# A change to a kernel

A Trainium2 kernel in raw Bass. Each change is traced through the code before it is run; then its result is given, and at the end why.

## The inputs

From the reference program:

~~~python
D_MODEL = 2048
BATCH = 1
SEQ = 256
DEPTH = 2
GRID_W = 64
CTX_LEN = 256
ROPE_THETA = 10000.0
Q_BLOCK = 128
LN_EPS = 1e-6
RMS_EPS = 1e-6
A_HEADS = 8
A_Q_LORA = 768
A_KV_LORA = 512
A_NOPE = 128
A_ROPE = 64
A_V = 128
A_SCALE = (A_NOPE + A_ROPE) ** -0.5
B_HEADS = 8
B_KV_HEADS = 2
B_GROUP = B_HEADS // B_KV_HEADS
B_HEAD_DIM = 128
B_SCALE = B_HEAD_DIM ** -0.5
A_WIDTH = A_HEADS * A_V
B_WIDTH = B_HEADS * B_HEAD_DIM
ATTN_WIDTH = A_WIDTH + B_WIDTH
ATTN_IN = A_Q_LORA + A_KV_LORA + A_ROPE + B_WIDTH + 2 * B_KV_HEADS * B_HEAD_DIM + ATTN_WIDTH
C_EXPAND = 2
C_WIDTH = C_EXPAND * D_MODEL
C_GROUPS = 16
C_GROUP_DIM = C_WIDTH // C_GROUPS
N_EVEN = (DEPTH + 1) // 2
N_ODD = DEPTH // 2
DEEPNORM_ALPHA = (2.0 * DEPTH) ** 0.25
DEEPNORM_BETA = (8.0 * DEPTH) ** -0.25
DEPTH_2 = 1
MIX_WIDTH = D_MODEL
HEAD_DIM = 128
DELTA_WIDTH = MIX_WIDTH // 2
N_DELTA_HEADS = DELTA_WIDTH // HEAD_DIM
DILATED_WIDTH = MIX_WIDTH - DELTA_WIDTH
N_BRANCH = 3
ATTN_BLOCK = 128
def setup_inputs(seed=0):
    out = dict(first_inputs(seed))
    for name, value in second_inputs(seed + 1).items():
        if name != "x":
            out[name + "_2"] = value
    return out
def setup_inputs(seed=0):
    import zlib
    import numpy as np
    out = dict(_drawn_inputs(seed))
    spreads = {}
    factors = {'ctx': 8.0,
     'c_ctx': 4.612,
     'ada_b': 8.0,
     'w_in_attn': 2.682,
     'wq_b': 8.0,
     'q_lora_norm': 8.0,
     'kv_lora_norm': 8.0,
     'wkv_b': 3.773,
     'q_norm_b': 8.0,
     'k_norm_b': 8.0,
     'norm_mix_w_2': 3.936,
     'delta_norm_w_2': 6.729,
     'norm_ffn_w_2': 11.956,
     'norm_final_w_2': 7.927}
    for name, (base, spread) in spreads.items():
        noise = np.random.default_rng([zlib.crc32(name.encode()), seed]).standard_normal(out[name].shape)
        drawn = base * np.exp(spread * noise) if base else spread * noise
        out[name] = __import__('jax').numpy.asarray(drawn.astype(out[name].dtype))
    for name, factor in factors.items():
        out[name] = (out[name] * factor).astype(out[name].dtype)
    return out
~~~

## The kernel

This version passes the check below. Parts that the changes do not touch are left out, as marked.

~~~python
from contextlib import ExitStack
import math
import numpy as np
import concourse.bass as bass
from concourse import mybir
F32 = mybir.dt.float32
F32R = mybir.dt.float32r
I32 = mybir.dt.int32
ALU = mybir.AluOpType
ACT = mybir.ActivationFunctionType
AX = mybir.AxisListType
D = 2048
KT = 16
T = 256
UNIT = 2048
SLOTS = 4
HIGH = 3
A_SCALE = (128 + 64) ** -0.5
B_SCALE = 128 ** -0.5
POOL = 53100
KEEP = 9312
ALPHA = 4.0 ** 0.25
EPS = 1e-6
# ... lines 24 to 27 left out
MAGIC = 12582912.0
PI = float(np.nextafter(np.float32(math.pi), np.float32(0.0)))
def axial(rot):
    r, col = np.meshgrid(np.arange(T // 64), np.arange(64), indexing="ij")
    r = r.reshape(-1).astype(np.float32)
    col = col.reshape(-1).astype(np.float32)
    n = rot // 4
    inv = np.power(np.float32(10000.0), -np.arange(n, dtype=np.float32) / np.float32(n)).astype(np.float32)
    ang = np.concatenate([r[:, None] * inv, col[:, None] * inv], axis=-1).astype(np.float32)
    ang = np.repeat(ang, 2, axis=1).T.astype(np.float64)
    return np.cos(ang).astype(np.float32), np.sin(ang).astype(np.float32)
def blocks(parts):
    cols, at, n = {}, [], 0
    for name, a in parts:
        a = np.asarray(a, np.float32)
        full = np.zeros((128, a.shape[1]), np.float32)
        full[:a.shape[0]] = a
        cols[name] = (n, a.shape[1])
        at.append(full)
        n += a.shape[1]
    return cols, np.ascontiguousarray(np.concatenate(at, axis=1))
# ... lines 49 to 95 left out
    def matmul(self, *a, **k):
        return ("matmul", a, k)
    def transpose(self, *a, **k):
        return ("transpose", a, k)
    def copy(self, *a, **k):
        return ("copy", a, k)
    def mul(self, *a, **k):
        return ("mul", a, k)
    def activation(self, *a, **k):
        return ("activation", a, k)
    def tensor_copy(self, *a, **k):
        return ("tensor_copy", a, k)
    def tensor_tensor(self, *a, **k):
        return ("tensor_tensor", a, k)
    def tensor_scalar(self, *a, **k):
        return ("tensor_scalar", a, k)
    def scalar_tensor_tensor(self, *a, **k):
        return ("scalar_tensor_tensor", a, k)
    def tensor_reduce(self, *a, **k):
        return ("tensor_reduce", a, k)
    def reciprocal(self, *a, **k):
        return ("reciprocal", a, k)
    def bn_stats(self, *a, **k):
        return ("bn_stats", a, k)
    def bn_aggr(self, *a, **k):
        return ("bn_aggr", a, k)
    def memset(self, *a, **k):
        return ("memset", a, k)
    def dma_start(self, *a, **k):
        return ("dma_start", a, k)
    def wait_ge(self, *a, **k):
        return ("wait_ge", a, k)
NOTED = Noted()
# ... lines 129 to 161 left out
class Queue:
    def __init__(self, sem):
        self.sem, self.n, self.ops, self.seen, self.held = sem, 0, [], {}, []
    def waits(self, deps):
# ... lines 166 to 180 left out
    def __call__(self, fn, *deps):
        self.n += 1
        self.ops.append((self.waits(deps), fn(NOTED), self.sem, 1))
        return (self.sem, self.n)
    def quiet(self, fn, *deps):
        self.ops.append((self.waits(deps), fn(NOTED), None, 0))
    def dma(self, fn, sem, *deps):
        self.ops.append((self.waits(deps), fn(NOTED), sem, 16))
    def hold(self, *deps):
        self.held = self.held + list(deps)
    def last(self):
        return (self.sem, self.n)
    def play(self, eng):
        for need, call, sem, k in self.ops:
            for s, v in need:
                eng.wait_ge(s, v)
            ins = issue(eng, *call)
            if sem is not None:
                ins.then_inc(sem, k)
def program(nc, a, out, cmaps):
    with ExitStack() as ctx:
        made = {}
        def sem(name):
            if name not in made:
                made[name] = ctx.enter_context(nc.semaphore(name))
            return made[name]
        base = -(-nc.sbuf_base // 32) * 32
        ctx.enter_context(nc.sbuf_tensor("slab", [128, POOL], F32))
        pieces = {}
        def piece(at, n, dt):
            if (at, n, dt) not in pieces:
                name = f"{'r' if dt == F32R else 'f'}_{at}_{n}"
                pieces[(at, n, dt)] = nc.alloc_sbuf_tensor_at(name, [128, n], dt, offset=base + 4 * at)
            return pieces[(at, n, dt)]
        banks = [ctx.enter_context(nc.psum_tensor(f"bank{i}", [128, 512], F32)) for i in range(8)]
        _, wanted = emit(a, out, cmaps, sem, piece, banks, None)
        (SP, PE, AC, DV, PO), _ = emit(a, out, cmaps, sem, piece, banks, wanted)
        block = ctx.enter_context(nc.Block())
        @block.sync
        def _(eng):
            SP.play(eng)
        @block.tensor
        def _(eng):
            PE.play(eng)
        @block.scalar
        def _(eng):
            AC.play(eng)
        @block.vector
        def _(eng):
            DV.play(eng)
        @block.gpsimd
        def _(eng):
            PO.play(eng)
def emit(a, out, cmaps, sem, piece, banks, wanted):
    if True:
        SP, PE, AC, DV, PO = (Queue(sem(n)) for n in ("s_sp", "s_pe", "s_act", "s_dve", "s_pool"))
        ring_sem = [sem(f"s_ring{i}") for i in range(SLOTS)]
        def shaped(v, dims):
            if len(dims) == 2:
                return v.rearrange("p (a b) -> p a b", a=dims[0])
            if len(dims) == 3:
                return v.rearrange("p (a b c) -> p a b c", a=dims[0], b=dims[1])
            return v
        class Region:
            def __init__(self, base, size):
                self.base, self.size, self.at = base, size, 0
            def place(self, *dims):
                n = int(np.prod(dims))
                o = self.base + self.at
                self.at += -(-n // 8) * 8
                assert self.at <= self.size, (self.at, self.size)
                return shaped(piece(o, n, F32)[:, :], dims), shaped(piece(o, n, F32R)[:, :], dims)
            def take(self, *dims):
                return self.place(*dims)[0]
        W = Region(0, UNIT * (SLOTS + HIGH))
        raw = [W.place(UNIT) for _ in range(SLOTS)]
        high = [W.place(UNIT) for _ in range(HIGH)]
        K = Region(W.size, KEEP)
        R = Region(W.size + KEEP, POOL - KEEP - W.size)
        spare = [(i, []) for i in range(8)]
        def bank():
            assert spare, "no bank has been given back"
            return spare.pop(0)
        def give(b, *readers):
            spare.append((b, list(readers)))
# ... lines 266 to 270 left out
        def load(n, w, k0, k, segs):
            s = n % SLOTS
            width = sum(c for _, c in segs)
            view = raw[s][0][:, 0:k * width].rearrange("p (k c) -> p k c", k=k)
            off = 0
            for c0, cw in segs:
                src = w[k0 * 128:(k0 + k) * 128, c0:c0 + cw].rearrange("(k p) c -> p k c", p=128)
                SP.dma(lambda e: e.dma_start(view[:, :, off:off + cw], src), ring_sem[s], slot_free[s])
                slot_count[s] += 16
                off += cw
            loaded[n] = (ring_sem[s], slot_count[s])
        def halve(n, k, width):
            x = k * width
            w = raw[n % SLOTS][0][:, 0:x]
            lo = raw[n % SLOTS][1][:, 0:x]
            hi = high[n % HIGH][1][:, 0:x]
            t = AC(lambda e: e.copy(hi, w), loaded[n], high_free[n % HIGH])
            halves[n] = DV(lambda e: e.tensor_tensor(lo, w, hi.bitcast(F32), ALU.subtract), t)
        def next_unit(w, k0, k, segs, split):
            n = len(needed)
            needed.append((w, k0, k, segs, split))
            plan = needed if wanted is None else wanted
            for j in range(n, min(n + SLOTS, len(plan))):
                if j not in loaded:
                    load(j, *plan[j][0:4])
            for j in range(n, min(n + HIGH, len(plan))):
                if plan[j][4] and j not in halves:
                    halve(j, plan[j][2], sum(c for _, c in plan[j][3]))
            return n
        def free_unit(n, *tokens):
            slot_free[n % SLOTS] = list(tokens)
            if needed[n][4]:
                high_free[n % HIGH] = list(tokens)
        def mm(o, lhsT, rhs, start, stop, *deps, mark=False):
            f = lambda e: e.matmul(o, lhsT, rhs, start=start, stop=stop, skip_group_check=True)
            if mark:
                return PE(f, *deps)
            PE.quiet(f, *deps)
        def turn_over(o, src, idn, *deps, mark=False):
            f = lambda e: e.transpose(o, src, idn)
            if mark:
                return PE(f, *deps)
            PE.quiet(f, *deps)
        later, due = [], []
        def advance():
            now, due[:] = list(due), list(later)
            later[:] = []
            for f in now:
                f()
        def settle():
            advance()
            advance()
        fill, side, filled, every = [], [], [0], [2, 1]
        def filler():
            if fill:
                fill.pop(0)()
        def step_aside():
            if side:
                side.pop(0)()
        def linear(w, kts, segs, outs, operands, split=False):
            advance()
            width = sum(c for _, c in segs)
            per = min(kts, UNIT // width)
            n = -(-kts // per)
            cuts = [kts * i // n for i in range(n + 1)]
# ... lines 336 to 343 left out
            for g in range(n):
                k = cuts[g + 1] - cuts[g]
                u = next_unit(w, cuts[g], k, segs, split)
                cut = lambda v: v[:, 0:k * width].rearrange("p (k c) -> p k c", k=k)
                here = halves[u] if split else loaded[u]
                for kt in range(cuts[g], cuts[g + 1]):
                    for q, ((b, free), members) in enumerate(groups):
                        for x, (i, o) in enumerate(members):
# ... lines 352 to 354 left out
                            if split:
                                hi = cut(high[u % HIGH][1])[:, kt - cuts[g], :]
                                lo = cut(raw[u % SLOTS][1])[:, kt - cuts[g], :]
                                for y, (l, r, extra) in enumerate((operands(kt, i, hi, 0), operands(kt, i, hi, 1),
                                                                   operands(kt, i, lo, 0))):
                                    tok = mm(o, l, r, first and y == 0, last and y == 2, here, free, extra,
                                             mark=mark and y == 2)
                            else:
                                l, r, extra = operands(kt, i, cut(raw[u % SLOTS][0])[:, kt - cuts[g], :])
                                tok = mm(o, l, r, first, last, here, free, extra, mark=mark)
# ... lines 365 to 367 left out
                filled[0] += 1
                if filled[0] % every[0] == 0:
                    filler()
                if filled[0] % every[1] == 0:
                    step_aside()
            return [(b, [o for _, o in members], ready[q]) for q, ((b, _), members) in enumerate(groups)]
        b4 = lambda v: v.unsqueeze(1).to_broadcast([128, 4, 128])
        c4 = lambda v: v.unsqueeze(2).to_broadcast([128, 4, 128])
        v4 = lambda v: v.rearrange("p (a b) -> p a b", a=4)
        s_const = sem("s_const")
        n_const = [0]
        def const(name, region, *deps):
            cols, width = cmaps[name]
            v = region.take(width)
            AC.dma(lambda e: e.dma_start(v, a["const_" + name]), s_const, *deps)
            n_const[0] += 16
            named = {k: v[:, c:c + n] for k, (c, n) in cols.items()}
            named["all"] = v
            return named, (s_const, n_const[0])
        C, c_ready = const("base", K)
        ident, ones, mean = C["ident"], C["ones"], C["mean"]
        eps = C["eps"]
        rows = {}
        plan = [("ada_b", a["ada_b"], 96), ("ln_g", a["ln_g"], 32), ("ln_b", a["ln_b"], 32),
                ("q_lora", a["q_lora_norm"], 6), ("kv_lora", a["kv_lora_norm"], 4),
                ("qn", a["q_norm_b"], 1), ("kn", a["k_norm_b"], 1), ("mix", a["norm_mix_w_2"], 16),
                ("dn", a["delta_norm_w_2"], 1), ("ffn", a["norm_ffn_w_2"], 16), ("fin", a["norm_final_w_2"], 16),
                ("c", a["c"], 16), ("c_ctx", a["c_ctx"], 16), ("conv", a["conv_qkv_w_2"], 120),
                ("fconv", a["conv_ffn_w_2"], 264)]
        total = sum(n for _, _, n in plan)
        nv = -(-total // 128)
        hall = R.take(KT, 512)
        vrow = R.take(nv, 128)
        col = K.take(nv * 128)
        s_vec = sem("s_vec")
        at, nvec = 0, 0
        for name, src, n in plan:
            if len(src.shape) == 1:
                flat = src.rearrange("(m p) -> m p", p=128)
            elif len(src.shape) == 2:
                flat = src.rearrange("a (m p) -> (a m) p", p=128)
            else:
                flat = src.rearrange("z a (m p) -> (z a m) p", p=128)
            rows[name] = at
            done = 0
            while done < n:
                k = min(n - done, 128 - at % 128)
                AC.dma(lambda e, d=vrow[at % 128:at % 128 + k, at // 128, :], s_=flat[done:done + k, :]:
                       e.dma_start(d, s_), s_vec)
                nvec += 16
                at += k
                done += k
        vec_in = (s_vec, nvec)
        def V(name, i=0, n=1):
            return col[:, rows[name] + i:rows[name] + i + n]
        xt = R.take(2, D)
        ct = R.take(2, D)
        s_x = sem("s_x")
        for t in range(2):
            SP.dma(lambda e, t=t: e.dma_start(ct[:, t, :], a["ctx"][0, t * 128:(t + 1) * 128, :]), s_x)
            SP.dma(lambda e, t=t: e.dma_start(xt[:, t, :], a["x"][0, t * 128:(t + 1) * 128, :]), s_x)
        x_in = (s_x, 64)
        b, free = bank()
        vt = []
        for i in range(nv):
            if i == 4:
                b2, free2 = bank()
            bb = banks[b if i < 4 else b2]
            k = min(128, total - 128 * i)
            vt.append(turn_over(bb[:, 128 * (i % 4):128 * (i % 4) + k], vrow[0:k, i, :], ident[0:k, 0:k],
                                vec_in, c_ready, free if i < 4 else free2, mark=True))
        e0 = AC(lambda e: e.copy(col[:, 0:512], banks[b][:, :]), vt[3])
        e1 = AC(lambda e: e.copy(col[:, 512:total], banks[b2][:, 0:total - 512]), vt[-1])
        give(b, e0)
        give(b2, e1)
        cols_in = [e0, e1]
        cv = K.take(16, 2)
        sc0 = AC(lambda e: e.activation(cv[:, :, 0], V("c", 0, 16), ACT.Silu), cols_in)
        sc1 = AC(lambda e: e.activation(cv[:, :, 1], V("c_ctx", 0, 16), ACT.Silu), cols_in)
        mod = [K.take(48, 2), K.take(48, 2)]
        mod_done = {}
        state_at = K.at
        acc = [K.take(512) for _ in range(2)]
        acc_free = [[], []]
        def on_vector(j, w, kt, first, dep, chain):
            s = cv[:, kt, j[1]:j[1] + 1]
            o = acc[j[0]]
            if first:
                return DV(lambda e: e.tensor_scalar(o, w, s, None, ALU.mult), dep, acc_free[j[0]], sc0, sc1)
            return DV(lambda e: e.scalar_tensor_tensor(o, w, s, o, ALU.mult, ALU.add), dep, chain)
        def ada_end(layer, blk, n, b, tok):
            src = banks[b][:, 0:4 * n].rearrange("p (m n) -> p m n", n=n)
            bias = V("ada_b", 48 * layer + 4 * blk, 4).unsqueeze(2).to_broadcast([128, 4, n])
            m = mod[layer][:, 4 * blk:4 * blk + 4, 0:n]
            t = DV(lambda e: e.tensor_tensor(m, src, bias, ALU.add), tok, cols_in)
            give(b, t)
            if 4 <= blk < 8:
                t = DV(lambda e: e.tensor_scalar(m, m, 1.0, None, ALU.add), t)
            mod_done[(layer, blk)] = t
        mrow = R.take(512)
        def ada_both(blk):
            b, free = bank()
            o = banks[b][0:2, :]
            ts = [None, None]
            for g in range(4):
                u = next_unit(a["ada_w"][0], 4 * g, 4, [(blk * 512, 512)], False)
                w = raw[u % SLOTS][0].rearrange("p (k c) -> p k c", k=4)
                for kt in range(3):
                    tok = mm(o, cv[:, 4 * g + kt, :], w[:, kt, :], g + kt == 0, False, loaded[u], free, sc0, sc1, mark=(kt == 2))
                for j in range(2):
                    ts[j] = on_vector((j, j), w[:, 3, :], 4 * g + 3, g == 0, loaded[u], ts[j])
                free_unit(u, tok, ts[1])
            def end():
                for j in range(2):
                    tok = mm(o, C["pick"][:, 8 * j:8 * j + 2], acc[j][:, :], False, j == 1, ts[j], c_ready, mark=True)
                    acc_free[j] = [tok]
                t = AC(lambda e: e.copy(mrow[0:2, :], o), tok, mrow_free)
                give(b, t)
                b2, free2 = bank()
                for i in range(4):
                    tok = turn_over(banks[b2][:, 2 * i:2 * i + 2], mrow[0:2, i * 128:(i + 1) * 128], ident[0:2, 0:2], t, free2,
                                    mark=(i == 3))
                mrow_free[:] = [tok]
                ada_end(0, blk, 2, b2, tok)
            return end
        mrow_free = []
        nacc, pending = [0], [None, None]
        def finish(j):
            if pending[j] is not None:
                f, pending[j] = pending[j], None
                f()
        def ada_later(layer, blk):
            state = {}
            def step(g):
                if g == 0:
                    state["j"] = nacc[0] % 2
                    nacc[0] += 1
                    state["t"] = None
                    finish(state["j"])
                j = state["j"]
                u = next_unit(a["ada_w"][layer], 4 * g, 4, [(blk * 512, 512)], False)
                w = raw[u % SLOTS][0].rearrange("p (k c) -> p k c", k=4)
                for kt in range(4):
                    state["t"] = on_vector((j, 0), w[:, kt, :], 4 * g + kt, g + kt == 0, loaded[u], state["t"])
                free_unit(u, state["t"])
                if g == 3:
                    pending[j] = lambda: end(j, state["t"])
                    later.append(lambda: finish(j))
            def end(j, t):
                b, free = bank()
                for i in range(4):
                    tok = mm(banks[b][:, i:i + 1], acc[j][:, i * 128:(i + 1) * 128], ones[:, 0:1], i == 0, True, t, free,
                             mark=(i == 3))
                acc_free[j] = [tok]
                ada_end(layer, blk, 1, b, tok)
            return [lambda g=g: step(g) for g in range(4)]
        X = K.take(KT, T)
# ... lines 525 to 528 left out
        xT = []
        srcs = [ct[:, 0, :], ct[:, 1, :], xt[:, 0, :], xt[:, 1, :]]
        for tt in (2, 3):
            for g in range(4):
                b, free = bank()
                for j in range(4):
                    tok = turn_over(banks[b][:, j * 128:(j + 1) * 128], srcs[tt][:, (4 * g + j) * 128:(4 * g + j + 1) * 128],
                                    ident, x_in, c_ready, free, mark=(j == 3))
                t = AC(lambda e, b=b, g=g, tt=tt: e.mul(
                    X[:, 4 * g:4 * g + 4, (tt - 2) * 128:(tt - 1) * 128],
# ... lines 539 to 541 left out
        for tt in range(4):
            for g in range(4):
                t = DV(lambda e, tt=tt, g=g: e.bn_stats(st[:, tt, g, :], srcs[tt][:, g * 512:(g + 1) * 512]), x_in)
            t = DV(lambda e, tt=tt: e.bn_aggr(mv[:, tt, :], st[:, tt, :, :]), t)
            t = AC(lambda e, tt=tt: e.activation(rs[:, tt, :], mv[:, tt, 1:2], ACT.Sqrt, bias=eps), t, c_ready)
            t = DV(lambda e, tt=tt: e.reciprocal(rs[:, tt, :], rs[:, tt, :]), t)
            t = DV(lambda e, tt=tt: e.tensor_scalar(srcs[tt], srcs[tt], mv[:, tt, 0:1], rs[:, tt, :],
                                                    ALU.subtract, ALU.mult), t, PE.last())
            normed.append(t)
        xhat = []
        for tt in range(4):
            for g in range(4):
                b, free = bank()
                for j in range(4):
                    tok = turn_over(banks[b][:, j * 128:(j + 1) * 128], srcs[tt][:, (4 * g + j) * 128:(4 * g + j + 1) * 128],
                                    ident, normed[tt], free, mark=(j == 3))
                f = lambda e, b=b, g=g, tt=tt: e.tensor_copy(
                    hall[:, 4 * g:4 * g + 4, tt * 128:(tt + 1) * 128], banks[b][:, :].rearrange("p (a b) -> p a b", a=4))
                t = DV(f, tok)
                give(b, t)
                xhat.append(t)
        for blk in range(8):
            ada_both(blk)()
        for layer, blk in [(0, i) for i in range(8, 12)] + [(1, i) for i in range(12)]:
            fill += ada_later(layer, blk)
        def modulate(kt):
            q = []
            for j, (lo, hi) in ((1, (0, 256)), (0, (256, 512))):
                v = hall[:, kt, lo:hi]
                sc, sh = mod[0][:, 16 + kt, j:j + 1], mod[0][:, kt, j:j + 1]
                dep = [mod_done[(0, kt // 4)], mod_done[(0, 4 + kt // 4)], xhat[-1]]
                if j:
                    q.append(DV(lambda e, v=v, sc=sc, sh=sh: e.tensor_scalar(v, v, sc, sh, ALU.mult, ALU.add), dep))
                else:
                    q.append(AC(lambda e, v=v, sc=sc, sh=sh: e.activation(v, v, ACT.Identity, bias=sh, scale=sc), dep))
            return q
        h_in = [modulate(kt) for kt in range(KT)]
        def phase():
            return [q.last() for q in (PE, AC, DV, PO)]
        prev = phase()
        R.at = KT * 512
        gate = R.take(KT, T)
        zone = R.at
        cq = R.take(6, T)
        ckv = R.take(4, 512)
        kpe = R.take(512)
        qb = R.take(8, T)
        kb = R.take(2, 512)
        vb = R.take(4, T)
        kn = hall[:, 0:8, :]
        va = hall[:, 8:16, :].rearrange("p a b -> p (a b)").rearrange("p (t c) -> p t c", t=4)
        fc, fc_ready = const("first", R, prev)
        qn = R.take(8, T)
        qp = R.take(8, T)
        tmp = [R.take(512) for _ in range(2)]
        tmp_free = [[], []]
        sqb = R.take(512)
        for q in (AC, DV, PO):
            q.hold(prev)
        w_in = a["w_in_attn"][0]
        def rhs_lat(kt):
            return hall[:, kt, 256:512]
        def evac(groups, dst, n, eng=None):
            toks, i = [], 0
            for x, (b, views, tok) in enumerate(groups):
                k = len(views)
                src = banks[b][0:views[0].shape[0], 0:k * n]
                if k > 1:
                    src = src.rearrange("p (a b) -> p a b", a=k)
                f = dst(i, k)
                t = AC(lambda e, f=f, src=src: e.copy(f, src), tok)
                give(b, t)
                toks.append(t)
                i += k
            return toks
        def plain(kt, i, w):
            return w[:, i * 128:(i + 1) * 128], rhs_lat(kt), h_in[kt]
        def both(kt, i, w):
            return w[:, i * 128:(i + 1) * 128], hall[:, kt, :], h_in[kt]
        t_cq = []
        for c0, m0, k in ((0, 0, 3), (384, 3, 3)):
            g = linear(w_in, KT, [(c0, 128 * k)], [(128, T)] * k, plain)
            t_cq += evac(g, lambda i, n, m0=m0: cq[:, m0 + i:m0 + i + n, :] if n > 1 else cq[:, m0 + i, :], T)
        g = linear(w_in, KT, [(768, 512)], [(128, 512)] * 4, both)
        t_ckv = evac(g, lambda i, n: ckv[:, i, :], 512)
# ... lines 627 to 641 left out
        def kpe_vb(kt, i, w):
            if i == 0:
                return w[:, 0:64], hall[:, kt, :], h_in[kt]
            return hall[:, kt, (i - 1) * 128:i * 128], w[:, 64:320], h_in[kt]
# ... lines 646 to 668 left out
        def head_rstd(tiles, scale, deps, dst):
            b, free = bank()
            tok = None
            for i, v in enumerate(tiles):
                s = tmp[i % 2][:, 0:T]
                t = AC(lambda e, s=s, v=v: e.activation(s, v, ACT.Square), deps, tmp_free[i % 2])
                tok = mm(banks[b][0:8, 0:T], C["pick"][:, 8 * i:8 * i + 8], s, i == 0, i == len(tiles) - 1, t, free, mark=True)
                tmp_free[i % 2] = [tok]
            t = AC(lambda e: e.activation(dst, banks[b][0:8, 0:T], ACT.Sqrt, bias=eps[0:8, :], scale=scale), tok)
            give(b, t)
            return DV(lambda e: e.reciprocal(dst, dst), t)
        def head_apply(v2, r, hs, gain, deps, out=None):
# ... lines 681 to 685 left out
            src = banks[b][:, 0:len(hs) * T].rearrange("p (a b) -> p a b", a=len(hs))
            o = out if out is not None else v2
            if isinstance(gain, float):
                t = DV(lambda e: e.scalar_tensor_tensor(o, v2, gain, src, ALU.mult, ALU.mult), tok)
            else:
                t = DV(lambda e: e.scalar_tensor_tensor(o, v2, gain, src, ALU.mult, ALU.mult), tok)
            give(b, t)
# ... lines 693 to 700 left out
        def do_qb():
            t = head_rstd([qb[:, i, :] for i in range(8)], 1.0 / 128, t_qb, hr[0:8, 0, :])
            for p in range(4):
                t2 = head_apply(qb[:, 2 * p:2 * p + 2, :], hr[0:8, 0, :], (2 * p, 2 * p + 1), V("qn"), t)
                qb_r.append(rope_pairs(qb[:, 2 * p:2 * p + 2, :].rearrange("p a b -> p (a b)"), 128, 512,
                                       fc["cosB"], fc["sinB"], t2))
# ... lines 707 to 709 left out
        def do_kb():
            tiles = [kb[:, 0, 0:T], kb[:, 0, T:512], kb[:, 1, 0:T], kb[:, 1, T:512]]
            t = head_rstd(tiles, 1.0 / 128, t_kb, hr[0:8, 1, :])
            for p in range(2):
                t2 = head_apply(kb[:, p, :].rearrange("p (a b) -> p a b", a=2), hr[0:8, 1, :], (2 * p, 2 * p + 1), V("kn"), t)
                kb_r.append(rope_pairs(kb[:, p, T:512], 128, T, fc["cosB"], fc["sinB"], t2))
            kb_r.append(rope_pairs(kpe[0:64, T:512], 64, T, fc["cosA"][0:64, :], fc["sinA"][0:64, :], t_kpe))
        later.append(do_kb)
        P = high[0][0][:, 0:1536].rearrange("p (a b) -> p a b", a=3)
        PT = [high[1][0][:, 1024 * i:1024 * i + 1024].rearrange("p (a b) -> p a b", a=4) for i in range(2)]
# ... lines 720 to 725 left out
        def attend(h, qt, scores, scale, u):
            b, free = bank()
            tok = scores(h, qt, banks[b], free)
            t = DV(lambda e: e.tensor_reduce(mx[:, 0, u:u + 1], banks[b][:, :], AX.X, ALU.max), tok)
            t = DV(lambda e: e.tensor_scalar(mx[:, 1, u:u + 1], mx[:, 0, u:u + 1], -scale, None, ALU.mult), t)
            pv = P[:, u % 3, :]
            t = AC(lambda e: e.activation(pv, banks[b][:, :], ACT.Exp, bias=mx[:, 1, u:u + 1], scale=scale,
                                          accum_out=mx[:, 2, u:u + 1]), t, p_free[u % 3])
            give(b, t)
            t = DV(lambda e: e.reciprocal(mx[:, 2, u:u + 1], mx[:, 2, u:u + 1]), t)
            return DV(lambda e: e.tensor_scalar(pv, pv, mx[:, 2, u:u + 1], None, ALU.mult), t)
        def turn_p(h, qt, u, t_p):
            b, free = bank()
            for k in range(4):
                tok = turn_over(banks[b][:, k * 128:(k + 1) * 128], P[:, u % 3, k * 128:(k + 1) * 128], ident, t_p, free,
                                mark=(k == 3))
            p_free[u % 3] = [tok]
            dst = PT[h % 2][:, :, qt * 128:(qt + 1) * 128]
            src = banks[b][:, :].rearrange("p (a b) -> p a b", a=4)
            t = AC(lambda e: e.copy(dst, src), tok, pt_free[h % 2])
            give(b, t)
            return t
        def times_v(h, vk, t_pt):
            b, free = bank()
            for k in range(4):
                tok = mm(banks[b][:, 0:T], vk(k), PT[h % 2][:, k, :], k == 0, k == 3, t_pt, free, mark=(k == 3))
            pt_free[h % 2] = [tok]
            t = DV(lambda e: e.tensor_tensor(gate[:, h, :], banks[b][:, 0:T], gate[:, h, :], ALU.mult), tok, t_gate[h])
            give(b, t)
            y_done[h] = t
        def scores_a(h, qt, o, free):
            r = [t_a[h // 2], kb_r]
            mm(o[:, :], qn[:, h, qt * 128:(qt + 1) * 128], kn[:, h, :], True, False, r, free)
            return mm(o[:, :], qp[0:64, h, qt * 128:(qt + 1) * 128], kpe[0:64, :], False, True, mark=True)
        def scores_b(h, qt, o, free):
            return mm(o[:, :], qb[:, h - 8, qt * 128:(qt + 1) * 128], kb[:, (h - 8) // 4, :], True, True,
                      [qb_r, kb_r, t_vb], free, mark=True)
# ... lines 763 to 779 left out
        def allow(n):
            for _ in range(min(n, len(steps))):
                side.append(steps.pop(0))
        for blk in (2, 3, 0, 1):
# ... lines 784 to 809 left out
            def kv(kt, i, w):
                if i < 2:
                    return w[:, 256 * i:256 * i + 128], ckv[:, kt, :], ckvn[kt]
                tt = i - 2
                v = w.rearrange("p (h b c) -> p h b c", h=2, b=2)[:, :, 1, :]
                return ckv[:, kt, tt * 128:(tt + 1) * 128], v, ckvn[kt]
# ... lines 816 to 832 left out
        while side:
            step_aside()
            filler()
        while fill:
            filler()
        settle()
        high_free[0] = [PE.last()]
        high_free[1] = [PE.last()]
        def out_proj(w, kts, rhs, gcol, gdep, split=False):
            res = []
            for blk in range(4):
                if split:
                    ops = lambda kt, i, w_, y: (w_[:, i * 128:(i + 1) * 128],) + rhs(kt, y)
                else:
                    ops = lambda kt, i, w_: (w_[:, i * 128:(i + 1) * 128],) + rhs(kt)
                g = linear(w, kts, [(512 * blk, 512)], [(128, T)] * 4, ops, split)
                for x, (b, views, tok) in enumerate(g):
                    i = 4 * blk + 2 * x
                    if gcol is None:
                        v = X[:, i:i + 2, :]
                        t = DV(lambda e: e.tensor_tensor(v, banks[b][:, :].rearrange("p (a b) -> p a b", a=2), v, ALU.add), tok, gdep)
                        res += [t, t]
                    else:
                        for j in range(2):
                            v, src, s = X[:, i + j, :], views[j], gcol(i + j)
                            t = DV(lambda e: e.scalar_tensor_tensor(v, src, s, v, ALU.mult, ALU.add), tok, gdep)
                            res.append(t)
                    give(b, t)
            return res
        def halves_of(f32, hi, lo, deps):
            t = AC(lambda e: e.copy(hi, f32), deps)
            return DV(lambda e: e.tensor_tensor(lo, f32, hi.bitcast(F32), ALU.subtract), t)
        def tiles_of(h, ts):
            return lambda kt, i, w, y: (w[:, i * 128:(i + 1) * 128], h[y][:, kt, :], ts[kt])
        def layer_norm(src, dst, deps):
            b, free = bank()
            for kt in range(KT):
                tok = mm(banks[b][:, 0:T], mean, src[:, kt, :], kt == 0, kt == KT - 1, deps[kt], free, mark=(kt == KT - 1))
            cen = []
            for q in range(8):
                v, o = src[:, 2 * q:2 * q + 2, :], dst[:, 2 * q:2 * q + 2, :]
                cen.append(DV(lambda e, v=v, o=o: e.tensor_tensor(
                    o, v, banks[b][:, 0:T].unsqueeze(1).to_broadcast([128, 2, T]), ALU.subtract), tok))
            give(b, cen[-1])
            b2, free = bank()
            for q in range(8):
                s = tmp[q % 2][:, :]
                t = AC(lambda e, q=q, s=s: e.activation(s.rearrange("p (a b) -> p a b", a=2), dst[:, 2 * q:2 * q + 2, :], ACT.Square),
                       cen[q], tmp_free[q % 2])
                for j in range(2):
                    tok = mm(banks[b2][:, 0:T], mean, s[:, j * T:(j + 1) * T], q + j == 0, q == 7 and j == 1, t, free, mark=(j == 1))
                tmp_free[q % 2] = [tok]
            t = AC(lambda e: e.activation(sqb[:, 0:T], banks[b2][:, 0:T], ACT.Sqrt, bias=eps), tok, DV.last())
            give(b2, t)
            t = DV(lambda e: e.reciprocal(sqb[:, 0:T], sqb[:, 0:T]), t)
            res = []
            for q in range(8):
                o = dst[:, 2 * q:2 * q + 2, :]
                t2 = DV(lambda e, o=o: e.tensor_tensor(o, o, sqb[:, 0:T].unsqueeze(1).to_broadcast([128, 2, T]), ALU.mult), t)
                res += [t2, t2]
            return res
        def affine(v, sc, sh, dep, i):
            if i % 2:
                return DV(lambda e: e.tensor_scalar(v, v, sc, sh, ALU.mult, ALU.add), dep)
            return AC(lambda e: e.activation(v, v, ACT.Identity, bias=sh, scale=sc), dep)
        t_x = out_proj(a["w_out_attn"][0], 16, lambda kt: (gate[:, kt, :], y_done[kt]),
                       lambda i: mod[0][:, 32 + i, 0:1], [mod_done[(0, i)] for i in range(8, 12)])
        t_x = layer_norm(X, X, t_x)
        t_x = [affine(X[:, i, :], V("ln_g", i), V("ln_b", i), t_x[i], i) for i in range(KT)]
        keep_tmp = (tmp, sqb)
        prev = phase()
        R.at = 0
        Hf, Hlo = R.place(KT, T)
        Hhi = R.place(KT, T)[1]
        fy, fylo = R.place(KT, T)
        fyhi = R.place(KT, T)[1]
        ub = [R.take(2, 512) for _ in range(2)]
        ac = [R.take(2, 512) for _ in range(2)]
        ft, ft_ready = const("fft", R, prev)
        tmp = [R.take(512) for _ in range(2)]
        sqb = R.take(512)
        tmp_free = [[], []]
        for q in (AC, DV, PO):
            q.hold(prev)
        t_h = layer_norm(X, Hf, t_x)
        m1 = [mod_done[(1, i)] for i in range(12)]
        hs = []
        for i in range(KT):
            v, hi, lo, sc, sh = Hf[:, i, :], Hhi[:, i, :], Hlo[:, i, :], mod[1][:, 16 + i, 0:1], mod[1][:, i, 0:1]
            t = DV(lambda e: e.tensor_scalar(v, v, sc, sh, ALU.mult, ALU.add), t_h[i], m1)
            hs.append(halves_of(v, hi, lo, t))
        t_h = hs
        t_xa = DV(lambda e: e.tensor_scalar(X[:, :, :], X[:, :, :], ALPHA, None, ALU.mult), t_h)
        H = (Hhi, Hlo)
        wf = a["w_in_fourier"][0]
        ub_free, ac_free = [[], []], [[], []]
        t_fy = [None] * 32
        def fourier(blk, t_u):
            u = ub[blk % 2]
            t_a, where = [], []
            for gi in range(2):
                A = ac[gi]
                toks = []
                for dt in range(2):
                    b, free = bank()
                    c = gi * 256 + dt * 128
                    for tt in range(2):
                        tok = mm(banks[b][:, :], u[:, tt, c:c + 128], ft[f"tok{tt}"], tt == 0, tt == 1, t_u, free, ft_ready,
                                 mark=(tt == 1))
                    t = AC(lambda e, b=b, dt=dt, A=A: e.copy(A[:, dt, :], banks[b][:, :]), tok, ac_free[gi])
                    give(b, t)
                    toks.append(t)
                t_a.append(toks)
            ub_free[blk % 2] = [PE.last()]
            for gi in range(2):
                A = ac[gi]
                b, free = bank()
                for mt in range(2):
                    o = banks[b][:, mt * T:(mt + 1) * T]
                    n = 0
                    for dt in range(2):
                        for nm, off in (("dc", 0), ("ds", T)):
                            tok = mm(o, ft[f"{nm}{dt}"][:, mt * 128:(mt + 1) * 128], A[:, dt, off:off + T],
                                     n == 0, n == 3, t_a[gi], free, mark=(n == 3))
                            n += 1
                ac_free[gi] = [tok]
                i = 4 * (blk % 4) + 2 * gi
                v = fy[:, i:i + 2, :]
                t = DV(lambda e, v=v, b=b: e.tensor_tensor(v, banks[b][:, :].rearrange("p (a b) -> p a b", a=2), v, ALU.mult),
                       tok, t_fg)
                give(b, t)
                t_fy[i] = t_fy[i + 1] = halves_of(v, fyhi[:, i:i + 2, :], fylo[:, i:i + 2, :], t)
        prev_proj = []
        for half in range(2):
            t_fg, t_fy = [], [None] * KT
            for blk in range(4):
                g = linear(wf, KT, [(4096 + 2048 * half + 512 * blk, 512)], [(128, T)] * 4, tiles_of(H, t_h), True)
                for x, (b, views, tok) in enumerate(g):
                    i = 4 * blk + 2 * x
                    t = AC(lambda e: e.activation(fy[:, i:i + 2, :], banks[b][:, :].rearrange("p (a b) -> p a b", a=2),
                                                  ACT.Silu), tok, prev_proj)
                    give(b, t)
                    t_fg.append(t)
            for blk in range(4 * half, 4 * half + 4):
                g = linear(wf, KT, [(512 * blk, 512)], [(128, 512)] * 2,
                           lambda kt, i, w, y: (H[y][:, kt, i * 128:(i + 1) * 128], w, t_h[kt]), True)
                t_u = []
                for i, (b, views, tok) in enumerate(g):
                    t_u.append(AC(lambda e: e.copy(ub[blk % 2][:, i, :], banks[b][:, :]), tok, ub_free[blk % 2]))
                    give(b, t_u[-1])
                later.append(lambda blk=blk, t_u=t_u: fourier(blk, t_u))
            settle()
            t_x = out_proj(a["w_out_fourier"][0][2048 * half:2048 * half + 2048, :], KT,
                           lambda kt, y: ((fyhi, fylo)[y][:, kt, :], t_fy[kt]),
                           lambda i: mod[1][:, 32 + i, 0:1], [m1, t_xa, t_x], True)
            prev_proj = [PE.last()]
        t_x = layer_norm(X, X, t_x)
        t_x = [affine(X[:, i, :], V("ln_g", 16 + i), V("ln_b", 16 + i), t_x[i], i) for i in range(KT)]
        def rms_all(src, dst, gname, deps):
            b, free = bank()
            for q in range(8):
                s = tmp[q % 2]
                t = AC(lambda e, q=q, s=s: e.activation(s.rearrange("p (a b) -> p a b", a=2), src[:, 2 * q:2 * q + 2, :], ACT.Square),
                       deps[2 * q], deps[2 * q + 1], tmp_free[q % 2])
                for j in range(2):
                    tok = mm(banks[b][:, 0:T], mean, s[:, j * T:(j + 1) * T], q + j == 0, q == 7 and j == 1, t, free, mark=(j == 1))
                tmp_free[q % 2] = [tok]
            t = AC(lambda e: e.activation(sqb[:, 0:T], banks[b][:, 0:T], ACT.Sqrt, bias=eps), tok, DV.last())
            give(b, t)
            t = DV(lambda e: e.reciprocal(sqb[:, 0:T], sqb[:, 0:T]), t)
            res = []
            for i in range(KT):
                v, x, g = dst[0][:, i, :], src[:, i, :], V(gname, i)
                t2 = DV(lambda e: e.scalar_tensor_tensor(v, x, g, sqb[:, 0:T], ALU.mult, ALU.mult), t)
                res.append(halves_of(v, dst[1][:, i, :], dst[2][:, i, :], t2) if len(dst) > 1 else t2)
            return res
        prev = phase()
        R.at = 0
        Hf, Hlo = R.place(KT, T)
        Hhi = R.place(KT, T)[1]
        H = (Hhi, Hlo)
# ... lines 1014 to 1025 left out
        R.at = sb_at
        s_pos = sem("s_pos")
        pos_i = posi.bitcast(I32)
        AC.dma(lambda e: e.dma_start(pos_i, a["positions_2"][0, :].partition_broadcast(32)), s_pos, prev)
        t = DV(lambda e: e.tensor_copy(ang[:, 0, :], pos_i), (s_pos, 16))
        t = DV(lambda e: e.tensor_scalar(ang[:, 0, :], ang[:, 0, :], dc["inv"][0:32, :], None, ALU.mult), t, dc_ready)
# ... lines 1032 to 1034 left out
        for j, off in ((0, 0.25), (1, 0.0)):
# ... lines 1036 to 1042 left out
            if j == 0:
                t = DV(lambda e: e.tensor_scalar(r, r, float(np.float32(math.pi / 2)), None, ALU.add), t)
            t = DV(lambda e: e.tensor_scalar(r, r, PI, -PI, ALU.min, ALU.max), t)
            t_cs = [AC(lambda e, j=j: e.activation(cs[:, j, :], r, ACT.Sin), t)]
        cos2, sin2 = cs[:, 0, :], cs[:, 1, :]
# ... lines 1048 to 1051 left out
        at, R.at = R.at, mix_at
# ... lines 1053 to 1055 left out
        R.at = at
# ... lines 1057 to 1064 left out
        nrt = [0]
        def rope_half(v, dep):
            n = nrt[0] % 2
            nrt[0] += 1
            b, free = bank()
            x = v[0:32, :, :]
            tok = mm(banks[b][0:32, 0:512], dc["half"][0:32, :], x.rearrange("p a b -> p (a b)"), True, True, dep, free, mark=True)
            o = rt[n][0:32, :].rearrange("p (a b) -> p a b", a=2)
            w_ = lambda y: y.unsqueeze(1).to_broadcast([32, 2, T])
# ... lines 1074 to 1079 left out
        at = cmaps["dil"][0]["mask00"][0]
        masks = [dc["all"][:, at + 768 * qt:at + 768 * qt + 768] for qt in range(2)]
        every[1] = 3
        def pair_steps(hf, rd):
            f = hf % 2
            def s1(hh, qt, u):
                S = Sb[:, u % 3, :]
# ... lines 1087 to 1103 left out
            def s2(hh, qt, u, t_p):
                S = Sb[:, u % 3, :]
# ... lines 1106 to 1135 left out
            def step(i):
                if i < len(us):
                    tp[i] = s1(us[i][0], us[i][1], 4 * hf + i)
                j = i - 2
                if 0 <= j < len(us):
                    tt_[j] = s2(us[j][0], us[j][1], 4 * hf + j, tp[j])
                j = i - 4
                if 0 <= j < len(us) and us[j][1] == 1:
                    s3(us[j][0], [tt_[j - 1], tt_[j]])
                if i == len(us) + 3:
                    pair_free[f] = [PE.last()]
# ... lines 1147 to 1172 left out
        R.at = mark0
# ... lines 1174 to 1205 left out
        st_free = [[], []]
        def conv(o, s, taps, width, dep):
            r = width // 2
            t = DV(lambda e: e.tensor_scalar(o, s, taps(r), None, ALU.mult), dep)
            for j in range(width):
                d = j - r
                if d == 0:
                    continue
                lo, hi = max(0, -d), T - max(0, d)
                t = DV(lambda e, j=j, d=d, lo=lo, hi=hi: e.scalar_tensor_tensor(
                    o[:, lo:hi], s[:, lo + d:hi + d], taps(j), o[:, lo:hi], ALU.mult, ALU.add), t)
            return t
        at = R.at
# ... lines 1219 to 1221 left out
        for blk in range(6):
# ... lines 1223 to 1234 left out
        for blk in range(2):
# ... lines 1236 to 1250 left out
        b, free = bank()
# ... lines 1252 to 1277 left out
        at, R.at = at, 0
# ... lines 1279 to 1283 left out
        R.at = at
# ... lines 1285 to 1289 left out
        at, K.at = K.at, state_at
        Sst = K.take(8, 128)
        K.at = at
# ... lines 1293 to 1448 left out
        R.at = 0
        Hf, Hlo = R.place(KT, T)
        Hhi = R.place(KT, T)[1]
        H = (Hhi, Hlo)
# ... lines 1453 to 1498 left out
        H = Hf
# ... lines 1500 to 1502 left out
        for tt in range(2):
            for q in range(4):
# ... lines 1505 to 1511 left out
                SP.dma(lambda e, o=o, tt=tt, q=q: e.dma_start(out[0, tt * 128:(tt + 1) * 128, q * 512:(q + 1) * 512], o), s_out, t)
        SP.quiet(lambda e: e.wait_ge(s_out, 16 * 8))
        return (SP, PE, AC, DV, PO), needed
NAMES = ["x", "c", "ctx", "c_ctx", "ada_w", "ada_b", "ln_g", "ln_b", "w_in_attn", "wq_b", "q_lora_norm", "kv_lora_norm",
# ... lines 1516 to 1518 left out
def kernel(**inputs):
# ... lines 1520 to 1523 left out
    for name in NAMES:
        v = np.ascontiguousarray(inputs[name])
        arrays[f"in_{name}"] = v
        aps[name] = nc.dram_tensor(f"in_{name}", v.shape, mybir.dt.from_np(v.dtype), kind="ExternalInput").ap()
    cmaps = {}
    for name, (cols, v) in constants().items():
        arrays[f"in_const_{name}"] = v
        cmaps[name] = (cols, v.shape[1])
        aps["const_" + name] = nc.dram_tensor(f"in_const_{name}", v.shape, F32, kind="ExternalInput").ap()
    out = nc.dram_tensor("out_0", (1, 256, 2048), F32, kind="ExternalOutput").ap()
# ... lines 1534 to 1537 left out
~~~

## The check

Each version is built for the chip and then run in the instruction-level simulator with its race detector on. The run must end, and the outputs must be finite and agree with the reference within bounds. A version can fail by a data race, a semaphore race, a deadlock, NaN or inf, wrong values, a read of memory that it has not written, or a refusal by the build. The simulator fills memory that was never written with NaN and refuses most reads of bytes that still belong to an earlier tile. The race detector takes semaphore waits and drains, with what follows from them, as order. Queue order serves between TensorE's matmuls and transposes, except in the row-tile case below; on another engine it does not order a compute instruction's write after an earlier compute instruction's read, whatever the distance. It also counts as data races, when nothing orders them, two engines on one PSUM bank and 32-partition quadrant, reads included; two matmuls from different row tiles of one tiling mode into one bank and quadrant; and two Pool instructions in which different Q7 cores both read or both write the same 16 partitions, the cores being counted from each operand's start partition. A wait on an engine's compute instruction covers its earlier compute instructions. Most reads of SBUF or PSUM bytes last written under another tensor's name are refused, padding included.

## Change 1, to the kernel above

~~~diff
--- before.py
+++ after.py
@@ -388,11 +388,11 @@
         ident, ones, mean = C["ident"], C["ones"], C["mean"]
         eps = C["eps"]
         rows = {}
-        plan = [("ada_b", a["ada_b"], 96), ("ln_g", a["ln_g"], 32), ("ln_b", a["ln_b"], 32),
+        plan = [("c", a["c"], 16), ("c_ctx", a["c_ctx"], 16), ("ada_b", a["ada_b"], 96), ("ln_g", a["ln_g"], 32), ("ln_b", a["ln_b"], 32),
                 ("q_lora", a["q_lora_norm"], 6), ("kv_lora", a["kv_lora_norm"], 4),
                 ("qn", a["q_norm_b"], 1), ("kn", a["k_norm_b"], 1), ("mix", a["norm_mix_w_2"], 16),
                 ("dn", a["delta_norm_w_2"], 1), ("ffn", a["norm_ffn_w_2"], 16), ("fin", a["norm_final_w_2"], 16),
-                ("c", a["c"], 16), ("c_ctx", a["c_ctx"], 16), ("conv", a["conv_qkv_w_2"], 120),
+                ("conv", a["conv_qkv_w_2"], 120),
                 ("fconv", a["conv_ffn_w_2"], 264)]
         total = sum(n for _, _, n in plan)
         nv = -(-total // 128)
@@ -417,6 +417,8 @@
                 nvec += 16
                 at += k
                 done += k
+            if at == 128:
+                vec_first = (s_vec, nvec)
         vec_in = (s_vec, nvec)
         def V(name, i=0, n=1):
             return col[:, rows[name] + i:rows[name] + i + n]
@@ -424,28 +426,27 @@
         ct = R.take(2, D)
         s_x = sem("s_x")
         for t in range(2):
-            SP.dma(lambda e, t=t: e.dma_start(ct[:, t, :], a["ctx"][0, t * 128:(t + 1) * 128, :]), s_x)
-            SP.dma(lambda e, t=t: e.dma_start(xt[:, t, :], a["x"][0, t * 128:(t + 1) * 128, :]), s_x)
+            AC.dma(lambda e, t=t: e.dma_start(ct[:, t, :], a["ctx"][0, t * 128:(t + 1) * 128, :]), s_x)
+            AC.dma(lambda e, t=t: e.dma_start(xt[:, t, :], a["x"][0, t * 128:(t + 1) * 128, :]), s_x)
         x_in = (s_x, 64)
-        b, free = bank()
-        vt = []
-        for i in range(nv):
-            if i == 4:
-                b2, free2 = bank()
-            bb = banks[b if i < 4 else b2]
-            k = min(128, total - 128 * i)
-            vt.append(turn_over(bb[:, 128 * (i % 4):128 * (i % 4) + k], vrow[0:k, i, :], ident[0:k, 0:k],
-                                vec_in, c_ready, free if i < 4 else free2, mark=True))
-        e0 = AC(lambda e: e.copy(col[:, 0:512], banks[b][:, :]), vt[3])
-        e1 = AC(lambda e: e.copy(col[:, 512:total], banks[b2][:, 0:total - 512]), vt[-1])
-        give(b, e0)
-        give(b2, e1)
-        cols_in = [e0, e1]
+        cols_in = []
+        def columns(lo, hi, dep):
+            b, free = bank()
+            for i in range(lo, hi):
+                k = min(128, total - 128 * i)
+                tok = turn_over(banks[b][:, 128 * (i - lo):128 * (i - lo) + k], vrow[0:k, i, :], ident[0:k, 0:k],
+                                dep, c_ready, free, mark=True)
+            n = min(128 * hi, total) - 128 * lo
+            t = AC(lambda e: e.copy(col[:, 128 * lo:128 * lo + n], banks[b][:, 0:n]), tok)
+            give(b, t)
+            cols_in.append(t)
+        columns(0, 1, vec_first)
         cv = K.take(16, 2)
         sc0 = AC(lambda e: e.activation(cv[:, :, 0], V("c", 0, 16), ACT.Silu), cols_in)
         sc1 = AC(lambda e: e.activation(cv[:, :, 1], V("c_ctx", 0, 16), ACT.Silu), cols_in)
         mod = [K.take(48, 2), K.take(48, 2)]
         mod_done = {}
+        columns(1, nv, vec_in)
         state_at = K.at
         acc = [K.take(512) for _ in range(2)]
         acc_free = [[], []]
@@ -562,7 +563,7 @@
                 xhat.append(t)
         for blk in range(8):
             ada_both(blk)()
-        for layer, blk in [(0, i) for i in range(8, 12)] + [(1, i) for i in range(12)]:
+        for layer, blk in [(0, i) for i in range(8, 12)] + [(1, i) for i in range(8)]:
             fill += ada_later(layer, blk)
         def modulate(kt):
             q = []
@@ -599,6 +600,7 @@
         for q in (AC, DV, PO):
             q.hold(prev)
         w_in = a["w_in_attn"][0]
+        every[0] = 1
         def rhs_lat(kt):
             return hall[:, kt, 256:512]
         def evac(groups, dst, n, eng=None):
@@ -915,7 +917,10 @@
         for q in (AC, DV, PO):
             q.hold(prev)
         t_h = layer_norm(X, Hf, t_x)
-        m1 = [mod_done[(1, i)] for i in range(12)]
+        m1 = [mod_done[(1, i)] for i in range(8)]
+        every[0] = 2
+        for blk in range(8, 12):
+            fill += ada_later(1, blk)
         hs = []
         for i in range(KT):
             v, hi, lo, sc, sh = Hf[:, i, :], Hhi[:, i, :], Hlo[:, i, :], mod[1][:, 16 + i, 0:1], mod[1][:, i, 0:1]
@@ -982,6 +987,7 @@
                     give(b, t_u[-1])
                 later.append(lambda blk=blk, t_u=t_u: fourier(blk, t_u))
             settle()
+            m1 = [mod_done[(1, i)] for i in range(8, 12)]
             t_x = out_proj(a["w_out_fourier"][0][2048 * half:2048 * half + 2048, :], KT,
                            lambda kt, y: ((fyhi, fylo)[y][:, kt, :], t_fy[kt]),
                            lambda i: mod[1][:, 32 + i, 0:1], [m1, t_xa, t_x], True)
~~~

### Trace

1. Hunks in order.
- H1: `plan` now starts with c (16), c_ctx (16), ada_b (96); alters `rows`, the DMA split into `vrow`, counts on `s_vec`.
- H2: new token `vec_first = (s_vec, nvec)`, taken when `at == 128`.
- H3: the `ct`/`xt` loads move from SP to AC on `s_x`; the transposes become `columns(0, 1, vec_first)` and `columns(1, nv, vec_in)`, one PSUM bank each; touches `col`, `cols_in`, `sc0`, `sc1`.
- H4: the early `fill` loses layer 1 blocks 8 to 11.
- H5: `every[0] = 1` during the first attention projections.
- H6: `m1` covers blocks 0 to 7; `every[0] = 2`; `ada_later(1, 8..11)` is queued in the Fourier phase.
- H7: `m1` is rebuilt from `mod_done[(1, 8..11)]` before `out_proj`.

2. H1, counts. total = 16+16+96+32+32+6+4+1+1+16+1+16+16+120+264 = 637, so nv = 5 and the last group has k = 637 − 512 = 125. Running the DMA loop:
- c: rows 0–15, nvec 16. c_ctx: rows 16–31, nvec 32. ada_b: k = min(96, 96) = 96, rows 32–127, nvec 48, at = 128.
- ln_g through fin: ten entries, 32+32+6+4+1+1+16+1+16+16 = 125 rows, at = 253, one DMA each, nvec 208.
- conv: k = 3, then 117, at = 373, nvec 240.
- fconv: k = 11, 128, 125, at = 637, nvec 288.
So `vec_in` = (s_vec, 288), eighteen DMAs. `V` looks up `rows[name]`, so every printed reader follows the new order.

3. H2, the partial wait. `vec_first` is set once, to (s_vec, 48), since `at` equals 128 only after ada_b. All eighteen DMAs are `AC.dma(..., s_vec)` with no dependency, so the scalar queue issues them back to back and all are in flight on one semaphore, each with `then_inc(sem, 16)`. The first transpose is `turn_over(banks[b][:, 0:128], vrow[0:128, 0, :], ident, dep, c_ready, free)` with dep = vec_first, giving `wait_ge(s_vec, 48)` on TensorE.

Question: does s_vec ≥ 48 mean that the first three DMAs have landed? The Trainium skill, "DMA: Bandwidth & Descriptors", states that completion is not first-in first-out per issuing engine, that on the hardware-generated path the sequencer posts 16 − k at once for a DMA on k engines, and that with two DMAs in flight on one semaphore the later one's increments can fill the count. Applied here: qn, kn and dn move one row each, q_lora six, kv_lora four. Any three of the eighteen completions make 48, for example qn, kn and dn finishing while the 96-row ada_b is still being written. Nothing makes the scalar queue wait for 48 before it issues the fourth DMA: no printed dependency sits on these calls, and `AC.hold` is first used much later. The passing code waited only for the full count `vec_in`, which a single set of increments can meet. The new wait at 48 of 288 can be met by different increments, on every build of this program: a semaphore race. `waits` is partly left out; it receives only the tokens passed, and none is passed to these DMAs.

The consequence behind it is a read of `vrow[0:128, 0, :]` unordered against the c, c_ctx and ada_b writes, but that read comes after the ambiguous wait.

4. H3, loads on AC. The four loads still add 4 × 16 on `s_x`, and `x_in = (s_x, 64)` is the full count. `ct` and `xt` are fresh `R.take` pieces with no earlier user. The scalar queue may issue plain DMAs. They are queued before the first `AC.copy` that waits on TensorE, so no wait cycle blocks them.

5. H3, bank shapes. `columns(0, 1, …)`: bank 0, columns 0:128, n = min(128, 637) − 0 = 128, copy to `col[:, 0:128]`. `columns(1, 5, …)`: bank 1; i = 1, 2, 3 write columns 0:128, 128:256, 256:384; i = 4 writes 384:509 with k = 125; n = 637 − 128 = 509 ≤ 512, copy to `col[:, 128:637]`, inside `col` of 640. The copy waits on the last `tok`, and matmuls finish in program order per the Trainium skill, "PSUM — Partial Sum Buffer". Every column copied was written by a transpose. Both banks return through `give(b, t)`.

6. H3, `cols_in` as a growing list. `Queue.__call__` evaluates `self.waits(deps)` on the spot, so `sc0` and `sc1` wait only on the first copy. They read `V("c", 0, 16)` = `col[:, 0:16]` and `col[:, 16:32]`, both written by that copy. `ada_end` runs after the second `columns` and waits on both tokens; ada_b sits at 32:128. The removed `e0`, `e1` waits are replaced by these. Readers such as `V("qn")` on VectorE follow an `ada_end` whose wait on the second copy precedes them in the queue. `K.take` order is unchanged, so `state_at` holds.

7. H4 and H5. The early `fill` holds (4 + 8) × 4 = 48 steps. With `every[0] = 1` one step runs per weight unit; `while fill: filler()` and `settle()` drain the rest before `mod_done[(0, 8..11)]` and `(1, 0..7)` are read. Reuse of `acc[j]` is guarded: `finish(state["j"])` at g == 0 runs the pending `end`, which sets `acc_free[j] = [tok]`, and the first `on_vector` waits on it. One question is banks: `end` calls `bank()` inside a `linear` holding up to four or more groups; the widest `linear` calls are partly left out, so the bank assert cannot be counted here.

8. H6 and H7. `mod[1][:, 16 + i]` and `mod[1][:, i]` belong to blocks 4–7 and 0–3, covered by the new `m1`. In half 0 there are eight `linear` calls of width 512 before `settle()` and `out_proj`: per = 4, n = 4 units, 32 units in all; at every second unit a step runs, 16 steps, exactly the four queued blocks. The parity of `filled[0]` does not matter over 32 consecutive counts. The last step is at unit 31 or 32, appends `finish(j)` to `later`, and `settle()` advances twice and runs it, so `mod_done[(1, 11)]` exists at H7. Block 10 ended four steps earlier and is finished by then too. `acc` and `cv` live in K, untouched by `R.at = 0`; `Sst` reuses `state_at` only later. The interleaved unsplit units shift the `high[n % HIGH]` index; `halve` looks ahead three units, and slot `n % 3` was last used by unit n − 3 or earlier, already passed through `free_unit`, so `high_free` is current.

9. Weighing. Steps 4 to 8 close, apart from a bank count in lines left out. The fault in step 3 is structural and is met at the very first TensorE instruction: `wait_ge(s_vec, 48)` with eighteen unordered DMAs incrementing `s_vec`. The stale read of `vrow` ranks second, as it follows from that wait. The forecast is failure by a semaphore race on `s_vec`.

Verdict before the run: it fails with a semaphore race (chance of passing: 4 in 100).

### Result

The version failed with a semaphore race.

~~~text
SemaphoreRace: PE (I-1657) waits for semaphore $110 s_vec >= 48, which can be met by Activation (I-22110) (incremented it to 16), Activation (I-22111) (incremented it to 32), Activation (I-22112) (incremented it to 48) and also by Activation (I-22125) (incremented it to 256), Activation (I-22126) (incremented it to 272), Activation (I-22127) (incremented it to 288): on hardware the wait may pass after either.
~~~

## Trying a fix

Step 3 found this: the PE wait `s_vec` >= 48 counts I-22110 to I-22112, yet any three of the eighteen DMAs, such as I-22125 to I-22127, can supply 48. The first three loads need their own semaphore, waited on at its full count; that keeps the early columns.

~~~diff
--- before.py
+++ after.py
@@ -420,4 +420,5 @@
             if at == 128:
                 vec_first = (s_vec, nvec)
+                s_vec, nvec = sem("s_vec_rest"), 0
         vec_in = (s_vec, nvec)
         def V(name, i=0, n=1):
~~~

`s_vec` now receives only the c, c_ctx and ada_b loads, 48 in total. The other fifteen DMAs raise `s_vec_rest` to 240, the new `vec_in`, and fill exactly the row groups that `columns(1, nv, vec_in)` reads. Both waits are for full counts. One more semaphore is used. The remaining risk is a fault that the first wait hid, in the moved fill steps or in the bank count through left-out `linear` lines; it looks small. Chance of passing: 87 in 100.

The patched version passed the check.

The run confirms in the build and simulator, not on a chip, that two full counts remove the race. The patch cures the fault: `columns(0, 1, vec_first)` can still start before the other fifteen loads land. The cost is one more semaphore. Making TensorE wait for 288 instead would also mend it, but would lose the early start. The moved fill steps passed only together with it.

## Why change 1 failed

The rule comes from the Trainium skill, "DMA: Bandwidth & Descriptors". Completion is not in issue order, and with several DMAs in flight on one semaphore, later increments can fill a partial count. The original kernel used the same semaphore but waited only on the full count `vec_in`, which needs every DMA.

A chip could be harmed too: the transpose could read `vrow[0:128, 0, :]` before its rows had landed. That skill page reports stale reads of this kind on trn2. This kernel on a chip: not run.

The trace in hindsight. The forecast was right, and step 3 decided it, using the counts of step 2.

Step 3 rested partly on the left-out `waits`, and the message confirms the wait. The consequence it named, the unordered read of `vrow`, follows from that wait and is gone in the patched version. Step 7 left the bank count open because the widest `linear` calls are left out. Step 8 assumed one count of `filled[0]` per weight unit beside left-out lines. The patched version keeps those edits unchanged and passed, so neither doubt led to a fault in the build or the simulator.

To carry over. When a change adds an early wait on part of a batch of DMAs, check every DMA on that semaphore that the wait does not count. Its increment is safe if it is ordered after the wait, or after the increments that the wait counts. If it is ordered after neither, as here, either give the early group a semaphore of its own, wait for the full count, or order the later DMAs behind the early ones.
